# A change to a kernel

A Trainium2 kernel in Tile. Each change is traced through the code before it is run; then its result is given, and at the end why.

## The inputs

From the reference program:

~~~python
D_MODEL = 1024
BATCH = 1
SEQ = 512
DEPTH = 1
N_META = 16
NORM_EPS = 1e-6
ATT_HEADS = 8
ATT_QK_DIM = 64
ATT_V_DIM = 2 * ATT_QK_DIM
ATT_QK_WIDTH = ATT_HEADS * 2 * ATT_QK_DIM
ATT_WIDTH = ATT_HEADS * ATT_V_DIM
Q_BLOCK = 128
DN_HEADS = 8
DN_K_DIM = 128
DN_V_DIM = 128
DN_KEY_WIDTH = DN_HEADS * DN_K_DIM
DN_WIDTH = DN_HEADS * DN_V_DIM
DN_CONV = 4
DN_CONV_CH = 2 * DN_KEY_WIDTH + DN_WIDTH
DN_CHUNK = 64
IN_SIZES = (ATT_QK_WIDTH, ATT_QK_WIDTH, ATT_WIDTH, ATT_WIDTH,
            DN_KEY_WIDTH, DN_KEY_WIDTH, DN_WIDTH, DN_WIDTH, DN_HEADS, DN_HEADS,
            D_MODEL, D_MODEL)
IN_DIM = sum(IN_SIZES)
kernel_name = 'hybrid_diffattn_gdn_block'
_drawn_inputs = setup_inputs
def setup_inputs(seed: int = 0) -> dict:
    key = jax.random.key(seed)
    ks = jax.random.split(key, 20)
    nrm = jax.random.normal
    dt = jnp.exp(jax.random.uniform(ks[8], (DEPTH, DN_HEADS)) * (math.log(0.1) - math.log(0.001))
                 + math.log(0.001))
    return {
        'x': nrm(ks[0], (BATCH, SEQ, D_MODEL), jnp.float32),
        'meta_tokens': nrm(ks[1], (N_META, D_MODEL), jnp.float32),
        'norm_w': 1.0 + 0.02 * nrm(ks[2], (DEPTH, D_MODEL), jnp.float32),
        'w_in': nrm(ks[3], (DEPTH, D_MODEL, IN_DIM), jnp.float32) * D_MODEL ** -0.5,
        'lambda_q1': 0.1 * nrm(ks[4], (DEPTH, ATT_QK_DIM), jnp.float32),
        'lambda_k1': 0.1 * nrm(ks[5], (DEPTH, ATT_QK_DIM), jnp.float32),
        'lambda_q2': 0.1 * nrm(ks[6], (DEPTH, ATT_QK_DIM), jnp.float32),
        'lambda_k2': 0.1 * nrm(ks[7], (DEPTH, ATT_QK_DIM), jnp.float32),
        'attn_norm_w': 1.0 + 0.02 * nrm(ks[9], (DEPTH, ATT_V_DIM), jnp.float32),
        'conv_w': nrm(ks[10], (DEPTH, DN_CONV, DN_CONV_CH), jnp.float32) * DN_CONV ** -0.5,
        'a_log': jnp.log(jax.random.uniform(ks[11], (DEPTH, DN_HEADS), jnp.float32, 1.0, 16.0)),
        'dt_bias': dt + jnp.log(-jnp.expm1(-dt)),
        'dn_norm_w': 1.0 + 0.02 * nrm(ks[12], (DEPTH, DN_V_DIM), jnp.float32),
        'w_branch_attn': nrm(ks[13], (DEPTH, ATT_WIDTH, D_MODEL), jnp.float32) * ATT_WIDTH ** -0.5,
        'w_branch_delta': nrm(ks[14], (DEPTH, DN_WIDTH, D_MODEL), jnp.float32) * DN_WIDTH ** -0.5,
        'w_out': nrm(ks[15], (DEPTH, D_MODEL, D_MODEL), jnp.float32) * D_MODEL ** -0.5,
        'final_norm_w': 1.0 + 0.02 * nrm(ks[16], (D_MODEL,), jnp.float32),
    }
def setup_inputs(seed=0):
    import zlib
    import numpy as np
    out = dict(_drawn_inputs(seed))
    spreads = {}
    factors = {'norm_w': 3.842,
     'lambda_k1': 7.321,
     'lambda_q2': 7.785,
     'lambda_k2': 2.936,
     'attn_norm_w': 8.0,
     'dn_norm_w': 8.0,
     'final_norm_w': 2.856}
    for name, (base, spread) in spreads.items():
        noise = np.random.default_rng([zlib.crc32(name.encode()), seed]).standard_normal(out[name].shape)
        drawn = base * np.exp(spread * noise) if base else spread * noise
        out[name] = __import__('jax').numpy.asarray(drawn.astype(out[name].dtype))
    for name, factor in factors.items():
        out[name] = (out[name] * factor).astype(out[name].dtype)
    return out
~~~

## The kernel

This version passes the check below. Parts that the changes do not touch are left out, as marked.

~~~python
from contextlib import ExitStack
import numpy as np
import concourse.bass as bass
import concourse.tile as tile
from concourse import mybir
from concourse.masks import make_identity
from concourse._compat import with_exitstack
F32 = mybir.dt.float32
F32R = mybir.dt.float32r
BF16 = mybir.dt.bfloat16
AF = mybir.ActivationFunctionType
ALU = mybir.AluOpType
AX = mybir.AxisListType
PSUM = bass.MemoryType.PSUM
P = 128
D = 1024
KB = D // P
NM = 16
SEQ = 512
L = NM + SEQ
H = 8
NC = SEQ // P
# ... lines 23 to 26 left out
def dense_order():
# ... lines 28 to 36 left out
    for c in range(KB):
        order += [("ga", c), ("ya", c)]
# ... lines 39 to 55 stand in the diff
    def here(self):
        if self.arrival:
            return self.arrival, SP
        return (self.end, self.engine) if self.engine else (self.task.time, self.task.src)
    def spawn(self, gen, rank=None):
        time, src = self.here() if self.task else (0.0, SP)
        self.tasks.append(Task(gen, self.task.rank if rank is None else rank, time, src))
# ... lines 63 to 68 stand in the diff
            self.free[engine] += ns
        else:
# ... lines 71 to 78 left out
        self.task, self.engine, self.end, self.arrival = task, engine, begin, 0.0
        task.want = next(task.gen, None)
        task.time, task.src = self.here()
# ... lines 82 to 85 left out
        self.task = self.engine = None
    def wait(self, task, since):
        task.time, task.src = max((task.time, task.src), since)
        self.resume(task, None, 0.0)
    def settle(self):
        moved = True
        while moved:
            moved = False
# ... lines 94 to 101 stand in the diff
                elif task.want in self.events:
                    self.wait(task, self.events[task.want])
                else:
                    continue
# ... lines 106 to 125 left out
class Engine:
    def __init__(self, plan, name, real):
        self.plan, self.name, self.real = plan, name, real
# ... lines 129 to 137 left out
    def time(self, op, args, kw):
# ... lines 139 to 157 left out
        if self.name == ACT:
            return (51 if op == "copy" and psum else 94) + n / 1.2 + 50 * scalar + 93 * ("accum_out" in kw)
# ... lines 160 to 163 left out
            return 300 + 164 * n
        return 100 + n / 1.1
# ... lines 166 to 172 stand in the diff
    ET = mybir.EngineType
    ctx.enter_context(tc.manual_schedule(engines={ET.PE, ET.DVE, ET.Activation, ET.Pool, ET.SP}))
# ... lines 175 to 177 left out
    def mk(pl, shape, dt, tag, bufs=None):
        uid[0] += 1
        kw = {} if bufs is None else {"bufs": bufs}
        return pl.tile(shape, dt, tag=tag, name=f"{tag}_{uid[0]}", **kw)
    cst, hnp, wp = pool("cst"), pool("hnp"), pool("wp")
    ps = pool("ps", space=PSUM)
    sctx, dctx, actx = ExitStack(), ExitStack(), ExitStack()
    sp = sctx.enter_context(tc.tile_pool(name="sp", bufs=1, side="right"))
# ... lines 186 to 203 stand in the diff
        return cst.tile(shape, dt, tag=name, name=name)
    ticks = {}
    def tick(event, n):
        ticks[event] = ticks.get(event, 0) + 1
        if ticks[event] == n:
            done(event)
    nwb = mk(sp, [P, D], F32, "nwb")
    A.dma_start(out=nwb, in_=prow[:, 1296:2320].broadcast_to([P, D]))
    plan.events["nwb"] = plan.arrival, SP
    mt = mk(sp, [P, 2 * P], F32, "mt")
    A.dma_start(out=mt, in_=meta)
    plan.events["x0"] = plan.arrival, SP
    plan.free.update({ACT: 3800.0, DVE: 1000.0, POOL: 2100.0})
    ident = const([P, P], F32, "ident")
# ... lines 218 to 222 left out
    same = mk(sp, [P, NM], F32, "same")
# ... lines 224 to 233 left out
    wA, wD, nlam = (const([P, 1], F32, n) for n in ("wA", "wD", "nlam"))
    def constants():
        yield DVE
        V.tensor_reduce(out=same, in_=ident.rearrange("p (k t) -> p t k", t=NM), axis=AX.X, op=ALU.add)
        yield DVE
        V.tensor_copy(out=samb, in_=same.unsqueeze(1).broadcast_to([P, KB, NM]))
# ... lines 240 to 257 left out
        V.tensor_copy(out=identb, in_=ident)
        yield DVE
        V.tensor_scalar(out=amask, in0=lower, scalar1=-1.0, scalar2=-NEG, op0=ALU.add, op1=ALU.mult)
        yield DVE
        V.tensor_tensor(out=upm, in0=blk16, in1=upper[0:32, 0:32], op=ALU.mult)
# ... lines 263 to 266 left out
        V.tensor_copy(out=rep16[:, 0:16], in_=ident[0:16, 0:16])
        V.tensor_copy(out=rep16[:, 16:32], in_=ident[0:16, 0:16])
# ... lines 269 to 271 left out
        V.tensor_scalar_mul(out=wA, in0=pc[:, 104:105], scalar1=0.5 * (1.0 - LAM_INIT))
        V.tensor_scalar_mul(out=wD, in0=pc[:, 105:106], scalar1=0.5)
# ... lines 274 to 276 left out
        V.tensor_tensor(out=lt, in0=pl4[:, :, 0, :], in1=pl4[:, :, 1, :], op=ALU.mult)
        ls, le = mk(sp, [P, 2], F32, "ls"), mk(sp, [P, 2], F32, "le")
        yield DVE
        V.tensor_reduce(out=ls, in_=lt, axis=AX.X, op=ALU.add)
        yield ACT
        A.activation(out=le, in_=ls, func=AF.Exp)
        yield DVE
        V.tensor_tensor(out=nlam, in0=le[:, 1:2], in1=le[:, 0:1], op=ALU.subtract)
        yield DVE
        V.tensor_scalar_add(out=nlam, in0=nlam, scalar1=-LAM_INIT)
        done("const")
    weights = {}
    def split(n, raw):
        if n < len(ORDER):
            kind, pl = "w", wp
        else:
            kind, pl = "wo", None
# ... lines 294 to 298 left out
        A.copy(out=wh, in_=raw)
        yield DVE
        wl = mk(pl, [P, D], F32R, f"{kind}l", SLOTS[kind])
        V.tensor_tensor(out=wl, in0=raw, in1=wh.bitcast(F32), op=ALU.subtract)
# ... lines 303 to 305 left out
    def load_weights(n):
        yield ("raw",)
        yield SP
        raw = slot(wp, [P, D], F32, "raw")
# ... lines 310 to 332 left out
    def normalise(n):
        yield f"x{n}"
        w = P if n == 0 else D
        ss, rs, dg = (mk(sp, [P, k], F32, t, 3) for k, t in ((1, "ss"), (1, "rs"), (P, "dg")))
        yield ACT
        A.activation(out=mk(sp, [P, D], F32, "sq", 1)[:, :w], in_=xt[n], func=AF.Square, accum_out=ss)
# ... lines 339 to 344 left out
        src = ss
        if n == 0:
# ... lines 347 to 351 left out
            src = pt[:, 0:1]
        yield DVE
        V.tensor_scalar(out=ss, in0=src, scalar1=1.0 / D, scalar2=EPS, op0=ALU.mult, op1=ALU.add)
# ... lines 355 to 357 left out
        G.tensor_tensor(out=rs, in0=ss, in1=mhalf[:, 0:1], op=ALU.pow)
        yield DVE
        V.tensor_scalar_mul(out=dg, in0=ident, scalar1=rs)
        yield f"xw{n}"
        def part(pt, dst):
            yield ACT
# ... lines 364 to 370 stand in the diff
            yield PE
            pt = bank("pat")
            if n == 0:
                T.matmul(pt[:, 0:P], xt[0], dg, start=True, stop=True)
                pt = pt[:, 0:P].rearrange("p (k t) -> p k t", t=NM)
                dst = (slice(None), slice(0, KB), slice(0, NM))
            else:
# ... lines 378 to 380 left out
                dst = (slice(None), slice(4 * hf, 4 * hf + 4), slice(NM + P * (n - 1), NM + P * n))
# ... lines 382 to 387 left out
    gc, egc, negegc, egl, edl = (const([P, 4, 8], F32, n) for n in ("gc", "egc", "negegc", "egl", "edl"))
# ... lines 389 to 392 left out
    def gates():
# ... lines 394 to 396 left out
        A.copy(out=wbs[0], in_=wbr)
        yield DVE
        V.tensor_tensor(out=wbs[1], in0=wbr, in1=wbs[0].bitcast(F32), op=ALU.subtract)
        bdT = mk(sp, [16, L], F32, "bdT")
        for t0, nn in FULL:
            for e in ("hn0", "hn1", "hn2") if t0 == 0 else ("hn3", "hn4"):
                yield e
            yield ("pat",)
            pt = None
            for k in range(KB):
                yield PE
                pt = pt if k else bank("pat")
                for m, (i, j) in enumerate(PASSES):
                    T.matmul(pt[0:16, :nn], wbs[i][:, k, :], hn[j][:, k, t0:t0 + nn],
# ... lines 411 to 417 stand in the diff
        bd = mk(sp, [P, 5, 16], F32, "bd")
        for n in range(5):
            t0 = NM + P * n if n < 4 else 0
            T.transpose(pt[:, 16 * n:16 * n + 16], bdT[:, t0:t0 + P], ident[0:16, 0:16])
        yield DVE
        V.tensor_copy(out=bd, in_=pt[:, 0:80].rearrange("p (n c) -> p n c", c=16))
# ... lines 424 to 432 left out
        A.activation(out=ea, in_=pr[:, 256:264], func=AF.Exp)
# ... lines 434 to 452 left out
        V.tensor_tensor(out=z, in0=bd[:, :, 8:16], in1=pr[:, 264:272].unsqueeze(1).broadcast_to([P, 5, 8]), op=ALU.add)
        yield DVE
        V.scalar_tensor_tensor(out=ab, in0=z, scalar=-1.0, in1=z, op0=ALU.mult, op1=ALU.max)
        yield ACT
        A.activation(out=u1, in_=ab, func=AF.Exp, scale=-1.0)
        yield DVE
        V.tensor_scalar_add(out=s1, in0=u1, scalar1=2.0)
        yield DVE
        V.reciprocal(out=s1, in_=s1)
        yield DVE
        V.tensor_tensor(out=s1, in0=s1, in1=u1, op=ALU.mult)
        yield DVE
        V.tensor_tensor(out=s2, in0=s1, in1=s1, op=ALU.mult)
        yield DVE
        V.tensor_scalar_mul(out=pp, in0=s2, scalar1=1.0 / 17)
# ... lines 468 to 471 left out
        V.scalar_tensor_tensor(out=pp, in0=pp, scalar=1.0, in1=s1, op0=ALU.add, op1=ALU.mult)
        yield DVE
        V.tensor_scalar_max(out=z, in0=z, scalar1=0.0)
        yield DVE
        V.scalar_tensor_tensor(out=z, in0=pp, scalar=2.0, in1=z, op0=ALU.mult, op1=ALU.add)
        yield DVE
        V.scalar_tensor_tensor(out=g, in0=z, scalar=-1.0, in1=ea.unsqueeze(1).broadcast_to([P, 5, 8]), op0=ALU.mult,
                               op1=ALU.mult)
# ... lines 480 to 482 left out
        V.tensor_copy(out=mv[:, 0, :], in_=g[0:16, 4, :])
        V.tensor_copy(out=mv[:, 1, :], in_=beta[0:16, 4, :])
# ... lines 485 to 488 left out
        pt = bank("pdl")
# ... lines 490 to 493 left out
        V.tensor_copy(out=flat(gc), in_=pt[:, 0:32])
# ... lines 495 to 521 left out
        V.tensor_tensor(out=msel, in0=pt[0:32, 64:80].rearrange("p (x h) -> p x h", h=2),
                        in1=hsel.unsqueeze(1).broadcast_to([32, 8, 2]), op=ALU.mult)
        tick("pt", 2)
        yield DVE
        V.tensor_reduce(out=mgb, in_=msel, axis=AX.X, op=ALU.add)
# ... lines 527 to 529 left out
        V.tensor_tensor(out=mr, in0=upm.unsqueeze(1).broadcast_to([32, 4, 32]),
                        in1=mg.unsqueeze(2).broadcast_to([32, 4, 32]), op=ALU.mult)
# ... lines 532 to 537 left out
        V.tensor_copy(out=mgc, in_=p3[0:32, 0:4])
        yield DVE
        V.tensor_tensor(out=medl, in0=p3[0:32, 4:8], in1=mgc, op=ALU.subtract)
        give("pdl", p3)
        yield ACT
        A.activation(out=medl, in_=medl, func=AF.Exp)
# ... lines 544 to 549 left out
        V.tensor_tensor(out=Em, in0=p3[0:32, 0:128].rearrange("p (g i) -> p g i", i=32),
                        in1=mgc.unsqueeze(2).broadcast_to([32, 4, 32]), op=ALU.subtract)
        give("pdl", p3)
        yield ACT
        A.activation(out=Em, in_=Em, func=AF.Exp)
# ... lines 555 to 559 left out
        late["ap"] = actx.enter_context(tc.tile_pool(name="ap", bufs=1, side="right"))
        done("ap")
    od = [rp.tile([P, SEQ], F32, tag=f"od{h}", name=f"od{h}") for h in range(H)]
    oa = [rp.tile([P, SEQ], F32, tag=f"oa{h}", name=f"oa{h}") for h in range(H)]
    pair, att = {}, {}
    def chunk(c, o=NM):
        return slice(o + P * c, o + P * (c + 1))
    def conv_silu(banks, chan, t_lo, dst_tag, tags=("pd", "pd")):
        n = L - t_lo
        yield ("xp",)
        xp = slot(dp, [P, L + 3], F32, "xp")
        if t_lo == 0:
            yield POOL
            G.memset(xp[:, 0:3], 0.0)
        for (pd, t0, w), tag in zip(banks, tags):
# ... lines 575 to 581 stand in the diff
        yield ACT
        A.activation(out=y, in_=xp[:, 3 + t_lo:3 + L], func=AF.Copy, scale=convw[:, chan, 3:4])
        for j in (2, 1, 0):
            yield DVE
            V.scalar_tensor_tensor(out=y, in0=xp[:, j + t_lo:j + L], scalar=convw[:, chan, j:j + 1], in1=y,
                                   op0=ALU.mult, op1=ALU.add)
        th = xp[:, :n]
        yield ACT
        A.activation(out=th, in_=y, func=AF.Tanh, scale=0.5)
        dst = y
        if dst_tag:
            yield (dst_tag,)
            dst = slot(dp, [P, n], F32, dst_tag)
        yield DVE
        V.scalar_tensor_tensor(out=dst, in0=th, scalar=1.0, in1=y, op0=ALU.add, op1=ALU.mult)
        give("xp")
        return dst, y
    def after_dk(h, banks, tags=("pd", "pd")):
# ... lines 600 to 608 left out
        A.activation(out=sq, in_=q, func=AF.Square)
        pair["q", h] = q, sq
        done(f"dq{h}")
    def after_gate(h, banks, dst, event):
        pd = banks[0][0]
        yield ("gth",)
        yield ACT
        th = slot(late["ap"], [P, SEQ], F32, "gth")
# ... lines 617 to 623 stand in the diff
        pd = banks[0][0]
        yield ("aq",)
        q = slot(late["ap"], [P, 2, SEQ], F32R, "aq")
        for m, hi in enumerate((slice(0, 64), slice(64, 128))):
            lo = slice(64, 128) if m == 0 else slice(0, 64)
            yield ACT
# ... lines 630 to 636 stand in the diff
        yield ("ak",)
        k = slot(late["ap"], [P, 2, 2, L], F32R, "ak")
        for m, r in enumerate((slice(0, 64), slice(64, 128))):
            for pd, t0, w in banks:
                yield ACT
                A.copy(out=k[r, m, 0, t0:t0 + w], in_=pd[r])
                yield DVE
# ... lines 644 to 650 stand in the diff
                G.dma_start(out=k[o, m], in_=k[r, m])
                tick(f"ak{h}", 2)
            spawn(move())
        att["k", h] = k
    def after_av(h, banks):
        yield ("vT",)
        vT = slot(late["ap"], [P, L], F32, "vT")
# ... lines 658 to 664 stand in the diff
            yield ("pat",)
            yield PE
            pt = bank("pat").rearrange("p (n d) -> p n d", d=P)
            for n in range(nn):
# ... lines 669 to 675 stand in the diff
    kt_, s_, sd_, vs_, qe_ = 0, 1, 2, 3, 4
    def delta_pair(gi):
        hs = (2 * gi, 2 * gi + 1)
        E_, name = {}, lambda t: f"{t}/{gi}"
        kd, vr, at, mt = {}, {}, {}, {}
# ... lines 681 to 684 left out
        sc = slot(dp, [P, 2, 4, 8], F32, "sc")
        yield ("km",)
        km, vm = slot(dp, [P, 32], F32, "km"), mk(dp, [P, 32], F32, "vm", SLOTS["km"])
# ... lines 688 to 704 left out
        def keys(i):
# ... lines 706 to 708 left out
            def head():
                yield POOL
                G.tensor_copy(out=km[:, 16 * i:16 * i + 16], in_=k[:, 0:NM])
                tick(name("km"), 2)
            spawn(head())
# ... lines 714 to 736 stand in the diff
                yield DVE
                V.tensor_scalar_mul(out=t4[:, :, vs_], in0=t4[:, :, kt_], scalar1=0.25)
                yield POOL
                G.tensor_tensor(out=t4[:, :, vs_], in0=t4[:, :, vs_], in1=phalf[:, 0:4], op=ALU.pow)
# ... lines 741 to 750 left out
        def values(i):
# ... lines 752 to 756 left out
            tick(name("vm"), 2)
# ... lines 758 to 778 stand in the diff
            yield f"dk{h}"
            k = pair["k", h]
            q, sq = pair["q", h]
            def norms():
                yield ("pdl",)
                yield PE
                pt = bank("pdl")
# ... lines 786 to 788 left out
                V.tensor_scalar(out=sc[:, i, :, qe_], in0=pt[:, 0:4], scalar1=128 * EPS, scalar2=128 * EPS * 4e-6,
                                op0=ALU.mult, op1=ALU.add)
# ... lines 791 to 793 left out
            yield f"E{h}"
            yield f"s{h}"
            yield ("MT",)
# ... lines 797 to 817 stand in the diff
            for b in range(4):
                def put(b=b):
                    yield SP
                    S.dma_start(
                        out=scr[16 * i:16 * i + 16].rearrange("(c b) j i -> b j c i", b=4)[b],
                        in_=mt[i][32 * b:32 * b + 32, :, 32 * b:32 * b + 32])
# ... lines 824 to 923 left out
        TT = slot(dp, [P, 8, P], F32, "TT")
        t64 = mk(dp, [P, 8, 64], F32, "t64", 1)
        xs = mk(dp, [P, 8, 32], F32, "xs", 1)
# ... lines 927 to 965 left out
        V.transpose(out=tdt.rearrange("p x j -> p (x j)"), in_=td.rearrange("p x j -> p (x j)"))
        done(name("tdt"))
        sl = [slice(32 * b, 32 * b + 32) for b in range(4)]
        def diagonal():
            yield name("clear")
            yield name("tdt")
            for b in (1, 0, 3, 2):
                yield ACT
                A.copy(out=TT[sl[b], :, sl[b]], in_=tdt[sl[b]])
                done(name(f"diag{b}"))
            yield ACT
            A.copy(out=t64[0:32, :, 0:32], in_=td[0:32])
            yield ACT
            A.copy(out=t64[32:64, :, 32:64], in_=td[32:64])
# ... lines 980 to 1030 stand in the diff
            V.tensor_copy(out=t64[64:128, 4 * i:4 * i + 4], in_=px[64:128])
# ... lines 1032 to 1038 stand in the diff
            V.tensor_scalar_mul(out=TT[0:64, 4 * i:4 * i + 4, 64:128], in0=py[0:64], scalar1=-1.0)
            give("pdl", py)
            done(f"T{hs[i]}")
        def steps(i):
            h = hs[i]
            yield f"T{h}"
            yield name("state")
            yield f"v{h}"
            yield f"sd{h}"
# ... lines 1048 to 1127 stand in the diff
            yield f"qe{h}"
            sq, co = vr[i], mk(dp, [P, NC], F32, "co", 2)
            yield ACT
            A.activation(out=sq, in_=o, func=AF.Square)
            yield DVE
            V.tensor_reduce(out=co, in_=sq, axis=AX.X, op=ALU.add)
            give("vr")
            yield DVE
            V.scalar_tensor_tensor(out=co, in0=co, scalar=1.0 / P, in1=sc[:, i, :, qe_], op0=ALU.mult, op1=ALU.add)
            yield POOL
            G.tensor_tensor(out=co, in0=co, in1=mhalf[:, 0:4], op=ALU.pow)
# ... lines 1139 to 1159 stand in the diff
            spawn(steps(i))
        yield name("TT")
        give("TT")
        yield name("delta")
        give("sc")
        tick("delta", H // 2)
    def attention(h):
# ... lines 1167 to 1177 left out
        def combine(i, st, es):
# ... lines 1179 to 1196 left out
            dst = pT[:, 0:i + 1, :].rearrange("p n q -> p (n q)")
            if i % 2:
                yield ACT
                A.copy(out=dst, in_=pt[:, :w])
            else:
                yield DVE
                V.tensor_copy(out=dst, in_=pt[:, :w])
            if i < NC - 1:
# ... lines 1205 to 1211 stand in the diff
                yield PE
                T.transpose(po[0:16, P:2 * P], es[0][:, N - 16:N], ident)
                give("e")
                yield ACT
                A.copy(out=pT[0:16, 4, :], in_=po[0:16, P:2 * P])
            yield PE
            for n in range(i + 2):
                r = slice(0, P) if n <= i else slice(0, 16)
                T.matmul(po[:, 0:P], pT[r, n if n <= i else 4, :], vs[r, n, :], start=n == 0, stop=n == i + 1)
# ... lines 1221 to 1227 stand in the diff
            yield ("e",)
            yield ("e",)
            st = mk(ap, [P, 8], F32, "ast", 3)
            es = [mk(ap, [P, L], F32, "e", SLOTS["e"])[:, :N] for _ in range(2)]
            sums = (l0[:, i:i + 1], st[:, 4:5])
            if N <= 512:
                yield ("psc",)
                yield PE
                sc = bank("psc")
# ... lines 1237 to 1242 left out
                for m in range(2):
                    yield ACT
                    A.activation(out=es[m], in_=sc[:, m, :N], func=AF.Exp, bias=st[:, 2 + m:3 + m], scale=0.125,
                                 accum_out=sums[m])
                give("psc")
            else:
                w = N // 2
                for m in range(2):
                    yield ("psc",)
                    yield PE
                    sc = bank("psc")
# ... lines 1254 to 1270 left out
        ss = mk(ap, [P, NC], F32, "ass", 2)
        yield ACT
        A.activation(out=sq, in_=o, func=AF.Square)
        yield DVE
        V.tensor_reduce(out=ss, in_=sq, axis=AX.X, op=ALU.add)
        give("e")
        yield DVE
        V.tensor_tensor(out=l0, in0=l0, in1=l0, op=ALU.mult)
        yield DVE
        V.tensor_scalar_mul(out=l0, in0=l0, scalar1=EPS)
        yield DVE
        V.scalar_tensor_tensor(out=ss, in0=ss, scalar=1.0 / P, in1=l0, op0=ALU.mult, op1=ALU.add)
# ... lines 1283 to 1285 left out
        V.tensor_tensor(out=o, in0=o, in1=ss.unsqueeze(2).broadcast_to([P, NC, P]), op=ALU.mult)
        yield f"az{h}"
        yield ("pat",)
        yield PE
        pt = bank("pat")
        for c in range(NC):
# ... lines 1292 to 1298 stand in the diff
    def again(tag, dt=F32):
        uid[0] += 1
        return rp.tile([P, SEQ], dt, tag=tag, name=f"{tag}_{uid[0]}")
    AFTER = dict(dk=after_dk, dv=after_dv, dq=after_dq, aq=after_aq, ak=after_ak, av=after_av)
    parts, th_, m1, mg = {}, {}, {}, {}
    def branch(h, of, name):
# ... lines 1305 to 1307 left out
        hi, lo = (mk(late["fp"], [P, SEQ], F32R, t, SLOTS["br"]) for t in ("brH", "brL"))
        yield ACT
        A.copy(out=hi, in_=of[h])
        yield DVE
        V.tensor_tensor(out=lo, in0=of[h], in1=hi.bitcast(F32), op=ALU.subtract)
# ... lines 1313 to 1324 stand in the diff
        if name == "yd":
# ... lines 1326 to 1337 stand in the diff
        hi, lo = again(f"oa{c}", F32R), mk(late["fp"], [P, SEQ], F32R, "mgL", KB)
        yield ACT
        A.copy(out=hi, in_=m1[c])
        yield DVE
        V.tensor_tensor(out=lo, in0=m1[c], in1=hi.bitcast(F32), op=ALU.subtract)
        mg[c] = hi, lo
        done(f"mg{c}")
# ... lines 1345 to 1353 stand in the diff
            for n in range(2):
                yield f"w{n}"
                for m, (i, j) in enumerate(PASSES):
                    for k in range(KB):
                        yield PE
                        T.matmul(dst[n][hb][:, c0:c0 + nn], weights[n][i][:, k * P:(k + 1) * P], hn[j][:, k, t0:t0 + nn],
# ... lines 1360 to 1365 left out
    def dense():
        yield from first_products()
        for n, (name, i) in list(enumerate(ORDER))[2:]:
# ... lines 1369 to 1373 left out
            banks = []
# ... lines 1375 to 1402 left out
        for hf in range(2):
            for tb in range(NC):
# ... lines 1405 to 1407 left out
                for k in range(KB):
# ... lines 1409 to 1416 left out
                    if tb == NC - 1 and k % 2:
                        give("wo")
                spawn(finish(hf, tb, pd, tag, fin[tb], fnw, xr), 1)
    def finish(hf, tb, pd, tag, ssq, fnw, xr):
        gp = late["gp"]
        t = xr[hf, tb]
# ... lines 1423 to 1429 stand in the diff
        give("th")
# ... lines 1431 to 1434 left out
        V.tensor_tensor(out=s, in0=ssq[:, 0:1], in1=ssq[:, 1:2], op=ALU.add)
        yield DVE
        V.tensor_scalar(out=s, in0=s, scalar1=1.0 / D, scalar2=EPS, op0=ALU.mult, op1=ALU.add)
# ... lines 1438 to 1478 left out
    for task, rank in ((loads(), 0), (constants(), 5), (gates(), 0), (deltas(), 0), (branches(), 1), (pools(), 0), (dense(), 4)):
# ... lines 1480 to 1509 left out
def kernel(**inputs):
# ... lines 1511 to 1514 left out
    for name, a in layout(inputs).items():
        a = np.ascontiguousarray(a)
        arrays[f"in_{name}_dram"] = a
        args.append(nc.dram_tensor(f"in_{name}_dram", a.shape, mybir.dt.from_np(a.dtype), kind="ExternalInput").ap())
    args.append(nc.dram_tensor("out_0_dram", (SEQ, D), F32, kind="ExternalOutput").ap())
# ... lines 1520 to 1523 left out
~~~

## The check

Each version is built for the chip and then run in the instruction-level simulator with its race detector on. The run must end, and the outputs must be finite and agree with the reference within bounds. A version can fail by a data race, a semaphore race, a deadlock, NaN or inf, wrong values, a read of memory that it has not written, or a refusal by the build. The simulator fills memory that was never written with NaN and refuses most reads of bytes that still belong to an earlier tile. Tile gives a tile its slot at its first write; tiles of one tag take their slots in the order in which the code first writes them, while other ready work may be reordered; a deadlock over slots is found when the kernel is built.

## Change 1, to the kernel above

~~~diff
--- before.py
+++ after.py
@@ -39,17 +39,21 @@
     return order
 ORDER = dense_order()
 PASSES = ((0, 0), (0, 1), (1, 0))
+BANKS = dict(pd=2, pat=2, pdl=3)
+ALL_BANKS = 6
 PE, DVE, ACT, POOL, SP = "PE", "DVE", "ACT", "POOL", "SP"
-SLOTS = dict(raw=3, w=2, wo=4, pd=2, psc=1, pat=2, pdl=4, xp=2, y=2, kT=2, qT=2, ktd=2, vr=2, E=2, AT=2, MT=2, sc=2, km=1,
+SLOTS = dict(raw=3, w=2, wo=4, psc=1, xp=2, y=2, kT=2, qT=2, ktd=2, vr=2, E=2, AT=2, MT=2, sc=2, km=1,
              ts=1, msub=1, TT=1, gth=1, aq=2, ak=1, vT=1, vs=1, e=4, pT=2, ao=1, br=8, th=2)
 class Task:
     def __init__(self, gen, rank, time, src):
         self.gen, self.rank, self.time, self.src, self.want, self.slot = gen, rank, time, src, (), 0
 class Plan:
     HOP = {PE: 200, DVE: 130, ACT: 140, POOL: 90, SP: 0}
-    def __init__(self, slots):
+    def __init__(self, slots, kinds, banks):
         self.free = dict.fromkeys((PE, DVE, ACT, POOL, SP), 0.0)
         self.slots = {k: [(0.0, SP, i) for i in range(n)] for k, n in slots.items()}
+        self.slots["bank"] = [(0.0, SP, i) for i in range(banks)]
+        self.kinds = dict(kinds)
         self.events, self.tasks = {}, []
         self.task, self.engine, self.end, self.arrival = None, None, 0.0, 0.0
         self.dma = self.hwdge = 0.0
@@ -63,6 +67,9 @@
     def done(self, event):
         self.events[event] = self.here()
     def give(self, slots, which=0):
+        if slots in self.kinds:
+            self.kinds[slots] += 1
+            slots = "bank"
         self.slots[slots].append((*self.here(), which))
     def spend(self, engine, ns):
         if self.task is None:
@@ -94,8 +101,13 @@
             for task in sorted(self.tasks, key=lambda t: t.rank):
                 if task.want == ():
                     self.wait(task, (0.0, SP))
-                elif isinstance(task.want, tuple) and self.slots[task.want[0]]:
-                    free = self.slots[task.want[0]]
+                elif isinstance(task.want, tuple):
+                    kind = task.want[0]
+                    free = self.slots["bank" if kind in self.kinds else kind]
+                    if not free or self.kinds.get(kind) == 0:
+                        continue
+                    if kind in self.kinds:
+                        self.kinds[kind] -= 1
                     free.sort()
                     *since, task.slot = free.pop(0)
                     self.wait(task, tuple(since))
@@ -166,7 +178,7 @@
 @with_exitstack
 def hybrid_block(ctx: ExitStack, tc: tile.TileContext, x, meta, wblk, wbd, wout, pcol, prow, out):
     nc = tc.nc
-    plan = Plan(SLOTS)
+    plan = Plan(SLOTS, BANKS, ALL_BANKS)
     T, V, A, G, S = (Engine(plan, n, e) for n, e in
                      ((PE, nc.tensor), (DVE, nc.vector), (ACT, nc.scalar), (POOL, nc.gpsimd), (SP, nc.sync)))
     spawn, done = plan.spawn, plan.done
@@ -186,18 +198,12 @@
     rp = pool("rp")
     dp = dctx.enter_context(tc.tile_pool(name="dp", bufs=1))
     late = {}
-    halves = [mk(ps, [P, 512], F32, "pdl", 2) for _ in range(SLOTS["pdl"] // 2)]
-    def bank(tag):
-        if tag == "pdl":
-            n = plan.task.slot
-            return halves[n // 2][:, n % 2 * 256:n % 2 * 256 + 256]
-        return mk(ps, [P, 2, 512] if tag == "psc" else [P, 512], F32, tag, SLOTS[tag])
+    banks_ = [mk(ps, [P, 512], F32, f"bank{n}") for n in range(ALL_BANKS)]
+    names_ = [b.tensor.name for b in banks_]
+    def bank(kind):
+        return mk(ps, [P, 2, 512], F32, kind, SLOTS[kind]) if kind == "psc" else banks_[plan.task.slot]
     def give(kind, at=None):
-        if kind == "pdl":
-            n = [h.tensor.name if hasattr(h, "tensor") else h.name for h in halves].index(at.tensor.name)
-            plan.give(kind, 2 * n + (at.offset % 512 >= 256))
-        else:
-            plan.give(kind)
+        plan.give(kind, names_.index(at.tensor.name) if kind in BANKS else 0)
     def slot(pl, shape, dt, tag):
         return mk(pl, shape, dt, tag, SLOTS[tag])
     def const(shape, dt, name):
@@ -364,7 +370,7 @@
             A.copy(out=hn[0][dst], in_=pt)
             yield DVE
             V.tensor_tensor(out=hn[1][dst], in0=pt, in1=hn[0][dst].bitcast(F32), op=ALU.subtract)
-            give("pat")
+            give("pat", pt)
             tick(f"hn{n}", 1 if n == 0 else 2)
         for hf in range(1 if n == 0 else 2):
             yield ("pat",)
@@ -411,7 +417,7 @@
                              start=k == 0 and m == 0, stop=k == KB - 1 and m == 2)
             yield DVE
             V.tensor_copy(out=bdT[:, t0:t0 + nn], in_=pt[0:16, :nn])
-            give("pat")
+            give("pat", pt)
         yield ("pdl",)
         yield PE
         pt = bank("pdl")
@@ -575,7 +581,7 @@
             yield ACT
             A.copy(out=xp[:, 3 + t0:3 + t0 + w], in_=pd)
             if tag:
-                give(tag)
+                give(tag, pd)
         yield ("y",)
         yt = slot(dp, [P, L], F32, "y")
         y = yt[:, :n]
@@ -617,7 +623,7 @@
         A.activation(out=th, in_=pd, func=AF.Tanh, scale=0.5)
         yield DVE
         V.scalar_tensor_tensor(out=dst, in0=th, scalar=1.0, in1=pd, op0=ALU.add, op1=ALU.mult)
-        give("pd")
+        give("pd", pd)
         give("gth")
         done(event)
     def after_aq(h, banks):
@@ -630,7 +636,7 @@
             A.copy(out=q[hi, m, :], in_=pd[hi])
             yield DVE
             V.tensor_tensor(out=q[lo, m, :], in0=pd[hi], in1=q[hi, m, :].bitcast(F32), op=ALU.subtract)
-        give("pd")
+        give("pd", pd)
         att["q", h] = q
         done(f"aq{h}")
     def after_ak(h, banks):
@@ -644,7 +650,7 @@
                 V.tensor_tensor(out=k[r, m, 1, t0:t0 + w], in0=pd[r], in1=k[r, m, 0, t0:t0 + w].bitcast(F32),
                                 op=ALU.subtract)
                 if m == 1:
-                    give("pd")
+                    give("pd", pd)
             o = slice(64, 128) if m == 0 else slice(0, 64)
             def move(o=o, r=r, m=m):
                 yield POOL
@@ -658,7 +664,7 @@
         for pd, t0, w in banks:
             yield ACT
             A.copy(out=vT[:, t0:t0 + w], in_=pd)
-            give("pd")
+            give("pd", pd)
         yield ("vs",)
         vs = slot(late["ap"], [P, 5, P], F32, "vs")
         for n0, nn, w in ((0, 4, P), (4, 1, 16)):
@@ -669,7 +675,7 @@
                 T.transpose(pt[0:w, n, :], vT[:, (n0 + n) * P:(n0 + n) * P + w], ident)
             yield ACT
             A.copy(out=vs[0:w, n0:n0 + nn, :], in_=pt[0:w, 0:nn, :])
-            give("pat")
+            give("pat", pt)
         give("vT")
         att["v", h] = vs
         done(f"av{h}")
@@ -714,23 +720,19 @@
             yield ("ktd",)
             kd[i] = slot(dp, [P, NC, P], F32, "ktd")
             t4 = sc[:, i, :, :]
-            for c2 in (0, 2):
-                yield ("pdl",)
-                yield PE
-                pt = bank("pdl").rearrange("p (c d) -> p c d", d=P)
-                for c in range(2):
-                    T.transpose(pt[:, c, :], k[:, chunk(c2 + c)], ident)
-                def evac(c2=c2, pt=pt):
-                    yield ACT
-                    A.copy(out=kd[i][:, c2:c2 + 2, :], in_=pt)
-                    give("pdl", pt)
-                    for c in (c2, c2 + 1):
-                        yield ACT
-                        A.activation(out=mk(dp, [P, P], F32, "sqk", 1), in_=kd[i][:, c, :], func=AF.Square,
-                                     accum_out=t4[:, c, kt_:kt_ + 1])
-                    tick(f"ss{h}", 2)
-                spawn(evac())
-            yield f"ss{h}"
+            yield ("pdl",)
+            yield PE
+            pt = bank("pdl").rearrange("p (c d) -> p c d", d=P)
+            for c in range(NC):
+                T.transpose(pt[:, c, :], k[:, chunk(c)], ident)
+            yield ACT
+            A.copy(out=kd[i], in_=pt)
+            give("pdl", pt)
+            done(f"kd{h}")
+            for c in range(NC):
+                yield ACT
+                A.activation(out=mk(dp, [P, P], F32, "sqk", 1), in_=kd[i][:, c, :], func=AF.Square,
+                             accum_out=t4[:, c, kt_:kt_ + 1])
             yield DVE
             V.tensor_scalar_add(out=t4[:, :, kt_], in0=t4[:, :, kt_], scalar1=4e-6)
             def root():
@@ -758,21 +760,16 @@
             yield ("vr",)
             vr[i] = slot(dp, [P, NC, P], F32, "vr")
             yield f"vs{h}"
-            for c2 in (0, 2):
-                yield ("pdl",)
-                yield PE
-                pt = bank("pdl").rearrange("p (c d) -> p c d", d=P)
-                for c in range(2):
-                    T.transpose(pt[:, c, :], v[:, chunk(c2 + c)], ident)
-                def evac(c2=c2, pt=pt):
-                    yield DVE
-                    V.tensor_tensor(out=vr[i][:, c2:c2 + 2, :], in0=pt,
-                                    in1=sc[:, i, c2:c2 + 2, vs_].unsqueeze(2).broadcast_to([P, 2, P]), op=ALU.mult)
-                    give("pdl", pt)
-                    tick(f"v{h}", 2)
-                spawn(evac())
-            yield f"v{h}"
+            yield ("pdl",)
+            yield PE
+            pt = bank("pdl").rearrange("p (c d) -> p c d", d=P)
+            for c in range(NC):
+                T.transpose(pt[:, c, :], v[:, chunk(c)], ident)
             give("y")
+            yield DVE
+            V.tensor_tensor(out=vr[i], in0=pt, in1=sc[:, i, :, vs_].unsqueeze(2).broadcast_to([P, NC, P]), op=ALU.mult)
+            give("pdl", pt)
+            done(f"v{h}")
         def products(i):
             h = hs[i]
             yield f"dq{h}"
@@ -797,21 +794,23 @@
             mt[i] = slot(dp, [P, NC, P], F32, "MT")
             yield ("AT",)
             at[i] = slot(dp, [P, NC, P], F32, "AT")
-            for c in range(NC):
+            for c2 in range(0, NC, 2):
                 yield ("pdl",)
                 yield PE
-                pg = bank("pdl")
-                T.matmul(pg[:, 0:P], k[:, chunk(c)], k[:, chunk(c)], start=True, stop=True)
-                T.matmul(pg[:, P:2 * P], k[:, chunk(c)], q[:, chunk(c, 0)], start=True, stop=True)
-                def evac(c=c, pg=pg):
+                pg = bank("pdl").rearrange("p (c x) -> p c x", x=2 * P)
+                for c in (c2, c2 + 1):
+                    T.matmul(pg[:, c - c2, 0:P], k[:, chunk(c)], k[:, chunk(c)], start=True, stop=True)
+                    T.matmul(pg[:, c - c2, P:2 * P], k[:, chunk(c)], q[:, chunk(c, 0)], start=True, stop=True)
+                def evac(c2=c2, pg=pg):
+                    for c in (c2, c2 + 1):
+                        yield DVE
+                        V.scalar_tensor_tensor(out=mt[i][:, c, :], in0=pg[:, c - c2, 0:P], scalar=sc[:, i, c, s_:s_ + 1],
+                                               in1=E_[i][:, c, :], op0=ALU.mult, op1=ALU.mult)
+                    tick(f"m{h}", 2)
                     yield DVE
-                    V.scalar_tensor_tensor(out=mt[i][:, c, :], in0=pg[:, 0:P], scalar=sc[:, i, c, s_:s_ + 1],
-                                           in1=E_[i][:, c, :], op0=ALU.mult, op1=ALU.mult)
-                    tick(f"m{h}", NC)
-                    yield DVE
-                    V.tensor_tensor(out=at[i][:, c, :], in0=pg[:, P:2 * P], in1=E_[i][:, c, :], op=ALU.mult)
+                    V.tensor_tensor(out=at[i][:, c2:c2 + 2, :], in0=pg[:, :, P:2 * P], in1=E_[i][:, c2:c2 + 2, :], op=ALU.mult)
                     give("pdl", pg)
-                    tick(f"a{h}", NC)
+                    tick(f"a{h}", 2)
                 spawn(evac())
             spawn(norms())
             yield f"m{h}"
@@ -980,51 +979,50 @@
             done(name("t64"))
         spawn(diagonal())
         yield ("pdl",)
-        px = None
+        yield PE
+        px = bank("pdl")
         for b in (1, 3):
-            yield PE
-            px = px or bank("pdl")
             for x_ in range(8):
                 T.matmul(px[sl[b], 32 * x_:32 * x_ + 32], mt[x_ // 4][sl[b - 1], x_ % 4, sl[b]], td[sl[b - 1], x_, :],
                          start=True, stop=True)
-            def evac(b=b, px=px):
-                dst, src = xs[sl[b]], px[sl[b]].rearrange("p (x j) -> p x j", j=32)
+        for b in (1, 3):
+            def evac(b=b):
+                dst, src = xs[sl[b]], px[sl[b], 0:256].rearrange("p (x j) -> p x j", j=32)
                 if b == 1:
                     yield DVE
                     V.tensor_copy(out=dst, in_=src)
                 else:
                     yield ACT
                     A.copy(out=dst, in_=src)
-                done(name(f"xs{b}"))
                 tick(name("px"), 2)
             spawn(evac())
         yield name("px")
         give("pdl", px)
         yield name("t64")
+        yield ("pdl",)
+        yield PE
+        pb = bank("pdl")
+        py = pb.rearrange("p (s x j) -> p s x j", s=2, j=32)
         for b in (1, 3):
-            yield ("pdl",)
-            yield PE
-            py = bank("pdl").rearrange("p (x j) -> p x j", j=32)
             for x_ in range(8):
-                T.matmul(py[sl[b - 1], x_, :], xs[sl[b], x_, :], TT[sl[b], x_, sl[b]], start=True, stop=True)
+                T.matmul(py[sl[b - 1], 0, x_, :], xs[sl[b], x_, :], TT[sl[b], x_, sl[b]], start=True, stop=True)
                 if b == 1:
-                    T.matmul(py[sl[b], x_, :], TT[sl[b], x_, sl[b]], xs[sl[b], x_, :], start=True, stop=True)
-            def evac(b=b, py=py):
-                if b == 1:
-                    yield DVE
-                    V.tensor_scalar_mul(out=t64[32:64, :, 0:32], in0=py[32:64], scalar1=-1.0)
-                    done(name("low"))
-                yield ACT
-                A.mul(TT[sl[b - 1], :, sl[b]], py[sl[b - 1]], -1.0)
-                give("pdl", py)
-                tick(name("up"), 2)
-            spawn(evac())
-        yield name("low")
-        yield name("up")
+                    T.matmul(py[sl[b], 1, x_, :], TT[sl[b], x_, sl[b]], xs[sl[b], x_, :], start=True, stop=True)
+        def low():
+            yield DVE
+            V.tensor_scalar_mul(out=t64[32:64, :, 0:32], in0=py[32:64, 1], scalar1=-1.0)
+            tick(name("levels"), 2)
+        spawn(low())
+        for b in (1, 3):
+            yield ACT
+            A.mul(TT[sl[b - 1], :, sl[b]], py[sl[b - 1], 0], -1.0)
+        tick(name("levels"), 2)
+        yield name("levels")
+        give("pdl", pb)
         def square(i):
             yield ("pdl",)
             yield PE
-            px = bank("pdl").rearrange("p (x j) -> p x j", j=64)
+            px = bank("pdl")[:, 0:256].rearrange("p (x j) -> p x j", j=64)
             for c in range(NC):
                 T.matmul(px[64:128, c, :], mt[i][0:64, c, 64:128], t64[0:64, 4 * i + c, :], start=True, stop=True)
             yield DVE
@@ -1032,7 +1030,7 @@
             give("pdl", px)
             yield ("pdl",)
             yield PE
-            py = bank("pdl").rearrange("p (x j) -> p x j", j=64)
+            py = bank("pdl")[:, 0:256].rearrange("p (x j) -> p x j", j=64)
             for c in range(NC):
                 T.matmul(py[0:64, c, :], t64[64:128, 4 * i + c, :], TT[64:128, 4 * i + c, 64:128], start=True, stop=True)
             yield DVE
@@ -1048,80 +1046,58 @@
             k, (q, _), o = pair["k", h], pair["q", h], mt[i]
             state = S_[i]
             for c in range(NC):
+                ev = f"{h}/{c}"
                 yield ("pdl",)
                 yield PE
                 pk = bank("pdl")
                 T.matmul(pk[:, 0:P], k[:, chunk(c)], state, start=True, stop=True)
-                t = {}
-                def rhs(c=c, pk=pk, t=t):
-                    yield DVE
-                    t["v"] = mk(dp, [P, P], F32, "vin", 2)
-                    V.scalar_tensor_tensor(out=t["v"], in0=pk[:, 0:P], scalar=negegc[:, c, h:h + 1], in1=vr[i][:, c, :],
-                                           op0=ALU.mult, op1=ALU.add)
-                    done(f"vin{h}/{c}")
-                    tick(f"pk{h}/{c}", 2)
-                spawn(rhs())
-                yield PE
                 T.matmul(pk[:, P:2 * P], q[:, chunk(c, 0)], state, start=True, stop=True)
                 if c == NC - 1:
                     give("kT")
                     give("qT")
-                def carry(c=c, pk=pk, t=t):
+                t = {}
+                def carry(c=c, pk=pk, t=t, ev=ev):
                     yield ACT
                     t["q"] = mk(dp, [P, P], F32, "qs", 2)
                     A.activation(out=t["q"], in_=pk[:, P:2 * P], func=AF.Copy, scale=egc[:, c, h:h + 1])
-                    done(f"qs{h}/{c}")
-                    tick(f"pk{h}/{c}", 2)
-                    yield f"pk{h}/{c}"
-                    give("pdl", pk)
+                    done(f"qs{ev}")
                 spawn(carry())
-                yield f"vin{h}/{c}"
-                yield ("pdl",)
+                yield DVE
+                vin = mk(dp, [P, P], F32, "vin", 2)
+                V.scalar_tensor_tensor(out=vin, in0=pk[:, 0:P], scalar=negegc[:, c, h:h + 1], in1=vr[i][:, c, :],
+                                       op0=ALU.mult, op1=ALU.add)
+                yield f"qs{ev}"
                 yield PE
-                pw = bank("pdl")
-                T.matmul(pw[:, 0:P], TT[:, 4 * i + c, :], t["v"], start=True, stop=True)
+                T.matmul(pk[:, 0:P], TT[:, 4 * i + c, :], vin, start=True, stop=True)
                 if c == NC - 1:
                     tick(name("TT"), 2)
-                def scaled(c=c, pw=pw, t=t):
+                def scaled(c=c, pk=pk, t=t, ev=ev):
                     yield ACT
                     t["u"] = mk(dp, [P, P], F32, "u", 2)
-                    A.activation(out=t["u"], in_=pw[:, 0:P], func=AF.Copy, scale=sc[:, i, c, s_:s_ + 1])
-                    done(f"u{h}/{c}")
-                    tick(f"pw{h}/{c}", 2)
+                    A.activation(out=t["u"], in_=pk[:, 0:P], func=AF.Copy, scale=sc[:, i, c, s_:s_ + 1])
+                    done(f"u{ev}")
                 spawn(scaled())
                 if c < NC - 1:
                     yield DVE
                     ud = mk(dp, [P, P], F32, "ud", 2)
-                    V.tensor_scalar_mul(out=ud, in0=pw[:, 0:P], scalar1=sc[:, i, c, sd_:sd_ + 1])
-                tick(f"pw{h}/{c}", 2)
-                def free(c=c, pw=pw):
-                    yield f"pw{h}/{c}"
-                    give("pdl", pw)
-                spawn(free())
-                yield ("pdl",)
-                po = bank("pdl")
+                    V.tensor_scalar_mul(out=ud, in0=pk[:, 0:P], scalar1=sc[:, i, c, sd_:sd_ + 1])
+                yield f"u{ev}"
+                yield PE
                 if c < NC - 1:
-                    yield PE
-                    T.matmul(po[:, P:2 * P], kd[i][:, c, :], ud, start=True, stop=True)
-                def output(c=c, po=po, t=t):
-                    yield f"u{h}/{c}"
-                    yield PE
-                    T.matmul(po[:, 0:P], at[i][:, c, :], t["u"], start=True, stop=True)
-                    yield f"qs{h}/{c}"
-                    yield DVE
-                    V.tensor_tensor(out=o[:, c, :], in0=po[:, 0:P], in1=t["q"], op=ALU.add)
-                    tick(f"po{h}/{c}", 2)
-                    tick(f"o{h}", NC)
-                    yield f"po{h}/{c}"
-                    give("pdl", po)
-                spawn(output())
+                    T.matmul(pk[:, P:2 * P], kd[i][:, c, :], ud, start=True, stop=True)
+                T.matmul(pk[:, 0:P], at[i][:, c, :], t["u"], start=True, stop=True)
                 if c < NC - 1:
                     yield DVE
                     new = mk(dp, [P, P], F32, "S", 4)
-                    V.scalar_tensor_tensor(out=new, in0=state, scalar=egl[:, c, h:h + 1], in1=po[:, P:2 * P],
+                    V.scalar_tensor_tensor(out=new, in0=state, scalar=egl[:, c, h:h + 1], in1=pk[:, P:2 * P],
                                            op0=ALU.mult, op1=ALU.add)
                     state = new
-                tick(f"po{h}/{c}", 2)
+                def output(c=c, pk=pk, t=t):
+                    yield DVE
+                    V.tensor_tensor(out=o[:, c, :], in0=pk[:, 0:P], in1=t["q"], op=ALU.add)
+                    give("pdl", pk)
+                    tick(f"o{h}", NC)
+                spawn(output())
             yield f"o{h}"
             give("AT")
             give("ktd")
@@ -1139,21 +1115,16 @@
             yield DVE
             V.tensor_tensor(out=o, in0=o, in1=co.unsqueeze(2).broadcast_to([P, NC, P]), op=ALU.mult)
             yield f"dz{h}"
-            for c2 in (0, 2):
-                yield ("pdl",)
-                yield PE
-                pt = bank("pdl")
-                for c in range(2):
-                    T.transpose(pt[:, c * P:(c + 1) * P], o[:, c2 + c, :], ident)
-                def evac(c2=c2, pt=pt):
-                    yield DVE
-                    part = od[h][:, c2 * P:c2 * P + 2 * P]
-                    V.scalar_tensor_tensor(out=part, in0=pt, scalar=wD, in1=part, op0=ALU.mult, op1=ALU.mult)
-                    give("pdl", pt)
-                    tick(f"od{h}", 2)
-                spawn(evac())
-            yield f"od{h}"
+            yield ("pdl",)
+            yield PE
+            pt = bank("pdl")
+            for c in range(NC):
+                T.transpose(pt[:, c * P:(c + 1) * P], o[:, c, :], ident)
             give("MT")
+            yield DVE
+            V.scalar_tensor_tensor(out=od[h], in0=pt, scalar=wD, in1=od[h], op0=ALU.mult, op1=ALU.mult)
+            give("pdl", pt)
+            done(f"od{h}")
             tick(name("delta"), 2)
         for i in range(2):
             spawn(square(i))
@@ -1205,7 +1176,7 @@
                 give("e")
                 yield ACT
                 A.copy(out=pT[0:16, 4, :], in_=pt[0:16, w:w + P])
-            give("pat")
+            give("pat", pt)
             yield ("pat",)
             po = bank("pat")
             if i == NC - 1:
@@ -1221,7 +1192,7 @@
             give("pT")
             yield ACT
             A.copy(out=o[:, i, :], in_=po[:, 0:P])
-            give("pat")
+            give("pat", po)
             tick(f"ao{h}", NC)
         for i in range(NC):
             N = NM + P * (i + 1)
@@ -1292,7 +1263,7 @@
             T.transpose(pt[:, c * P:(c + 1) * P], o[:, c, :], ident)
         yield DVE
         V.scalar_tensor_tensor(out=oa[h], in0=pt, scalar=wA, in1=oa[h], op0=ALU.mult, op1=ALU.mult)
-        give("pat")
+        give("pat", pt)
         give("ao")
         done(f"oa{h}")
         tick("att", H)
@@ -1313,12 +1284,13 @@
         parts[name, h] = hi, lo
         done(f"{name}/{h}")
     def after_sigmoid(c, banks):
+        pd = banks[0][0]
         yield "fp"
         yield ("th",)
         yield ACT
         th = slot(late["fp"], [P, SEQ], F32, "th")
-        A.activation(out=th, in_=banks[0][0], func=AF.Tanh, scale=0.5)
-        give("pd")
+        A.activation(out=th, in_=pd, func=AF.Tanh, scale=0.5)
+        give("pd", pd)
         th_[c] = th
     def after_branch(name, c, banks):
         pd, th = banks[0][0], th_[c]
@@ -1326,12 +1298,12 @@
             m1[c] = again(f"od{c}")
             yield DVE
             V.scalar_tensor_tensor(out=m1[c], in0=th, scalar=1.0, in1=pd, op0=ALU.add, op1=ALU.mult)
-            give("pd")
+            give("pd", pd)
             give("th")
             return
         yield DVE
         V.scalar_tensor_tensor(out=th, in0=th, scalar=1.0, in1=pd, op0=ALU.add, op1=ALU.mult)
-        give("pd")
+        give("pd", pd)
         yield DVE
         V.tensor_tensor(out=m1[c], in0=m1[c], in1=th, op=ALU.add)
         give("th")
@@ -1345,9 +1317,10 @@
     def first_products():
         yield ("psc",)
         sc = bank("psc")
-        yield ("pd",)
-        yield ("pd",)
-        dst = [(bank("pd"), bank("pd")), (sc[:, 0, :], sc[:, 1, :])]
+        dst = [[], (sc[:, 0, :], sc[:, 1, :])]
+        for _ in range(2):
+            yield ("pd",)
+            dst[0].append(bank("pd"))
         for t0, nn, hb, c0, ev in ((0, 144, 0, 0, ("hn0", "hn1")), (144, 128, 0, 144, ("hn2",)), (272, 256, 1, 0, ("hn3", "hn4"))):
             for e in ev:
                 yield e
@@ -1423,7 +1396,7 @@
         yield f"xr{hf}{tb}"
         yield DVE
         V.scalar_tensor_tensor(out=t, in0=pd, scalar=0.5, in1=t, op0=ALU.mult, op1=ALU.add)
-        give(tag)
+        give(tag, pd)
         yield ("th",)
         yield ACT
         A.activation(out=slot(late["fp"], [P, SEQ], F32, "th"), in_=t, func=AF.Square, accum_out=ssq[:, hf:hf + 1])
~~~

### Trace

1. Hunks in diff order.
 - Constants: `BANKS = dict(pd=2, pat=2, pdl=3)`, `ALL_BANKS = 6`. `Plan` gets one list `slots["bank"]` plus a count per kind; `give` and `settle` follow.
 - `bank`/`give`: six lasting tiles `bank0..bank5` of [P,512] replace the `pd` and `pat` tiles and the `pdl` halves. `psc` stays [P,2,512].
 - normalise, gates, conv, gate, aq, ak, av, attention, sigmoid, branch, finish: `give` now names its tile.
 - keys, values: four transposes into one bank.
 - products: two chunks per bank.
 - 32-wide levels: one `px`, then one `pb` split in two.
 - square: a 256-column slice.
 - steps: one bank `pk` per chunk instead of three half banks.
 - Output transposes: one bank. first_products: one `bank` call after each `yield ("pd",)`.

2. PSUM space. Six [P,512] F32 tiles are 2 KiB per partition each, one bank each. `psc` with one slot of [P,2,512] is two banks. The total is 8 of 8. Before it was 2+2+2+2 = 8, so nothing grows. The `pool` helper's default slot count is in left-out lines; `const` relies on the same helper with one tag per name.

3. Does the token logic keep two tasks off one bank? `settle` skips when `not free or self.kinds.get(kind) == 0`, else it decrements and pops one (time, src, index). For `psc`, `kinds.get` is None and passes. `bank(kind)` reads `plan.task.slot`. In `first_products` the first `yield ("pd",)` sets slot a and `bank("pd")` takes it before the second yield sets slot b. The old pair of yields followed by two calls would have returned b twice; the new loop closes that. `give` finds the index through `at.tensor.name`; views from `rearrange` and slices already went through that attribute for `pdl`. The two-bank path of `dense` is in left-out lines.

4. Can the caps, 7 in sum against 6 banks, lock the plan? With 2 `pat` and 3 `pdl` out, one bank remains for `pd`. A dense product holding one `pd` and wanting a second needs a `pat` or `pdl` release. Of the printed holders, `evac` in products waits only for DVE, values for DVE, keys for ACT, steps for `qs{ev}` and `u{ev}` (ACT tasks without tokens), the levels for `px` and `levels`, attention for ACT/DVE. None of these waits on a dense product while holding. `first_products` holds two `pd` while waiting for `hn`, and normalise then has four banks. No cycle shows.

5. Keys. `pt` is [P,4,128], and `A.copy(out=kd[i], in_=pt)` matches [P,NC,P]. The four Square activations write `t4[:, c, kt_]` inline, ahead of the DVE add, so the removed `ss{h}` wait has no reader left here. Values: `give("y")` follows the last transpose, the last printed read of `v`; the multiply reads only `pt` and `sc`. `done(f"v{h}")` is reached after the multiply is issued.

6. Products. `pg` is [P,2,256]. For c2=0, c=0 writes columns 0:128 and 128:256, c=1 writes 256:384 and 384:512. Each is a single matmul with start=True. The Trainium skill, PSUM page, says the flag clears bits over the whole bank, not data, and nothing accumulates here, so earlier products survive. `m{h}` is ticked once by each of two evacs against a count of 2, after both `mt` chunks; `a{h}` likewise. For c2=2 the slice `E_[i][:, 2:4, :]` is [P,2,128], matching `pg[:, :, P:2 * P]`.

7. Levels. `px` receives b=1 on partitions 32:64 and b=3 on 96:128, columns 0:256; the copies read `px[sl[b], 0:256]`. The event `xs{b}` is gone; matmuls reading `xs` follow `yield name("px")`, which needs both copies. `pb` as [P,2,8,32] fills 512 columns. b=1 writes rows 0:32 in half 0 and rows 32:64 in half 1; b=3 writes rows 64:96 in half 0. Do row tiles collide? b=1 reads rows 32:64, b=3 reads 96:128: different row tiles, one bank, but quadrants 0 and 1 against 2. That skill page measures the collision per bank and quadrant, though it also quotes a stricter vendor sentence about row tiles. The old `px` had the same shape of access, with row tiles 0 and 2 into quadrants 1 and 3.
 `low` reads `py[32:64, 1]`, [32,8,32]; the two ACT ops read `py[sl[b-1], 0]`. `levels` gets one tick from `low` and one after both ACT ops: 2. Then `give`.

8. Square: [:, 0:256] with j=64 gives [P,4,64], the old shape, so whole-tile reads such as `px[64:128]` still match `t64[64:128, 4i:4i+4]`.

9. Steps, chunk 0. PE writes `pk` 0:128 (k·state) and 128:256 (q·state). ACT reads the second into `qs`, DVE the first into `vin`. `yield f"qs{ev}"` puts the ACT read before any rewrite, and `vin` is issued inline before the TT matmul overwrites 0:128. ACT and DVE then read w for `u` and `ud`. After `yield f"u{ev}"` PE writes 128:256 (kd·ud) and 0:128 (at·u); both old readers have been issued, so Tile adds the waits. DVE reads 128:256 for `new`, then `output` reads 0:128 and gives the bank. `new` is issued before `output` is spawned, so `give` follows every read. Chunk 1 repeats with its own bank. Chunk 3 skips `ud`, the kd matmul and `new`; `give("kT")` and `give("qT")` follow the last `k`, `q` matmuls. ACT and DVE on one bank are kept apart because it is one tensor for Tile.

10. Rings there: `vin`, `u`, `ud` have two slots, and each is read inline before its head makes the next, at most one per head. `qs` lives until `output`. Could chunk c+1's `qs` be issued first with the other head's alive? `output(c)` is ready for DVE right after `new`, while the next `qs` needs two matmuls and two hops. The old `output` also had to go through PE, so the new lifetime is shorter. Only a long DVE queue could open this; the planner's order is not printed in full.

11. Final transposes. `pt` holds 4×128 columns; the multiply takes [P,512] for `pt` and `od[h]`. `give("MT")` follows the last read of `o`. Sigmoid and branch give `pd` after their last read. `ak` gives only at m==1, after both row halves are read.

12. Left-out code that asks for `pdl` now gets 512 columns instead of 256; the printed parts slice it (`pt[:, 0:32]`, `p3[0:32, 0:128]`, `pt[:, 0:80]`). Left-out `give` calls on `pat` or `pd` without a tile cannot be judged.

13. Weighing. No certain fault was found. The riskiest new access is the reuse of `pk` within a chunk, closed by `yield f"qs{ev}"` and `yield f"u{ev}"`. What remains is slot deadlock from the shared banks or `qs`, and unseen users of `bank`. The forecast is a pass.

Verdict before the run: it passes the check (chance of passing: 85 in 100).

### Result

The version deadlocked.

~~~text
DeadlockException: Deadlock detected!
Tile qs_277_1935 (needed by I-1936, InstActivation from kernel.py::148) is waiting for a slot of tag 'qs' of pool 'dp' (bufs=2); all of that tag's slots are held by qs_265_1898, qs_268_1907.
Tile raw_301_2095 (needed by I-2096, InstDMACopy from kernel.py::148) is waiting for a slot of tag 'raw' of pool 'wp' (bufs=3); all of that tag's slots are held by raw_230_1607, raw_241_1742, raw_279_1939.
If the tiles on a line above must be live at the same time, raise bufs= for their tag or give some of them another tag.
  line 1493, in kernel: with tile.TileContext(nc) as tc:
~~~

## Trying a fix

Step 10 named this opening: `qs` lives until `output`. The message confirms it: I-1936 needs qs_277_1935 while qs_265_1898 and qs_268_1907 hold both slots of `dp`. The line for raw_301_2095 (I-2096) is likely a follower, its three holders awaiting ACT work behind I-1936. A repair can keep a third `qs` unissued until an add is issued; a planner token does that without SBUF.

~~~diff
--- before.py
+++ after.py
@@ -43,5 +43,5 @@
 ALL_BANKS = 6
 PE, DVE, ACT, POOL, SP = "PE", "DVE", "ACT", "POOL", "SP"
-SLOTS = dict(raw=3, w=2, wo=4, psc=1, xp=2, y=2, kT=2, qT=2, ktd=2, vr=2, E=2, AT=2, MT=2, sc=2, km=1,
+SLOTS = dict(raw=3, w=2, wo=4, psc=1, xp=2, y=2, kT=2, qT=2, ktd=2, vr=2, E=2, AT=2, MT=2, sc=2, km=1, qs=2,
              ts=1, msub=1, TT=1, gth=1, aq=2, ak=1, vT=1, vs=1, e=4, pT=2, ao=1, br=8, th=2)
 class Task:
@@ -1058,6 +1058,7 @@
                 t = {}
                 def carry(c=c, pk=pk, t=t, ev=ev):
+                    yield ("qs",)
                     yield ACT
-                    t["q"] = mk(dp, [P, P], F32, "qs", 2)
+                    t["q"] = slot(dp, [P, P], F32, "qs")
                     A.activation(out=t["q"], in_=pk[:, P:2 * P], func=AF.Copy, scale=egc[:, c, h:h + 1])
                     done(f"qs{ev}")
@@ -1096,4 +1097,5 @@
                     yield DVE
                     V.tensor_tensor(out=o[:, c, :], in0=pk[:, 0:P], in1=t["q"], op=ALU.add)
+                    give("qs")
                     give("pdl", pk)
                     tick(f"o{h}", NC)
~~~

A third `qs` is now written only after an add that reads an earlier one has been issued, so its slot wait points backwards in the code. The holder of a token needs only ACT, PE and DVE turns to reach its `give("qs")`, so the token adds no cycle. SBUF space is unchanged. The order shifts a little, and another ring without a token, such as `S`, `u` or one in left-out lines, could show a fault that this one hid. Chance of passing: 85 in 100.

The patched version passed the check.

The pass confirms that rationing the two `qs` slots removes the deadlock; it does not show which heads or chunks met. That the `raw` wait only followed agrees with the pass, since no `raw` line was touched, though the token may also have shifted the planner's order. The patch cures the fault and keeps one bank per chunk. A third `qs` in flight never had a slot; its wait now stands in the planner: `carry`, and so the `TT` matmul behind `yield f"qs{ev}"`, may wait. The patched version was not run on a chip.

## Why change 1 failed

The deciding rule is the message's: a tag's live tiles must fit its `bufs`, and the last read of one must not stand behind work that waits for its slot. In the passing kernel `qs` had two slots and no token either. There `output` was spawned before the state update, and the `q` matmul came after `spawn(rhs())` and a second `yield PE`. Likely that order kept the count at two; no printed line guaranteed it.

On a chip. The build stops while the instructions are being ordered, so no program exists and nothing reaches a chip.

The trace in hindsight. Step 10 went wrong. It asked about chunk c+1's `qs` with the other head's alive, then dropped it: "the new lifetime is shorter. Only a long DVE queue could open this". Neither claim was checked. The reason given, that the old `output` had to go through PE, is no difference: the new add also needs the `at` matmul on PE, and it now comes after `new` as well.

`qs` was absent from `SLOTS`, and `yield f"qs{ev}"` waits for the tile to be written, not for a free slot. Counting one unfinished `output`, the other head and the next `carry` gives three. The patched version supplies the missing reservation.

Step 13 kept a `qs` deadlock as a remaining risk but forecast a pass without counting the live tiles. Step 4 examined only bank tokens, so its "No cycle shows" did not cover tile tags.

To carry over. When a change moves a tile's first write or last read relative to other work, count that tag's live tiles over all tasks sharing it, including the next first write that can be issued before that last read. An event that marks the write does not reserve a slot.
